# A change to a kernel

A Trainium2 kernel in Tile. Each change is traced through the code before it is run; then its result is given, and at the end why.

## The inputs

From the reference program:

~~~python
D_MODEL = 1024
BATCH = 1
SEQ = 1024
DEPTH = 1
CHUNK = 64
P_DIM = 256
SB_HEAD_DIM = 64
SB_WIDTH = 3 * D_MODEL // 8
SB_HEADS = SB_WIDTH // SB_HEAD_DIM
SB_QBLOCK = 128
ML_HEADS = 4
ML_WIDTH = 3 * D_MODEL // 8
ML_HEAD_DIM = ML_WIDTH // ML_HEADS
CONV_K = 4
SGU_WIDTH = D_MODEL - SB_WIDTH - ML_WIDTH
SGU_GROUPS = 4
SGU_GROUP_DIM = SGU_WIDTH // SGU_GROUPS
SGU_BLOCK = 128
IN_SPLITS = (SB_WIDTH, SB_WIDTH, SB_WIDTH, ML_WIDTH, ML_WIDTH, ML_WIDTH, ML_WIDTH, ML_HEADS, ML_HEADS, SGU_WIDTH, SGU_WIDTH)
N_IN = 3 * SB_WIDTH + 4 * ML_WIDTH + 2 * ML_HEADS + 2 * SGU_WIDTH
N_GROUPS = 4
EXPERTS_PER_GROUP = 8
N_EXPERTS = N_GROUPS * EXPERTS_PER_GROUP
TOP_K = 2
D_EXPERT = D_MODEL // 4
MOE_BLOCK = 512
EPS = 1e-6
kernel_name = "hymba_style_sb_mlstm_gmlp_hmoe_ple"
F32 = jnp.float32
~~~

The reference program's inputs, by name, type and shape:

~~~text
x: float32 [1, 1024, 1024]
p: float32 [1, 1, 1024, 256]
norm1_g: float32 [1, 1024]
w_in: float32 [1, 1024, 3208]
conv_w: float32 [1, 4, 768]
conv_b: float32 [1, 768]
igate_b: float32 [1, 4]
fgate_b: float32 [1, 4]
mnorm_g: float32 [1, 384]
sb_out_g: float32 [1, 384]
sgu_ln_g: float32 [1, 256]
sgu_ln_b: float32 [1, 256]
sgu_w: float32 [1, 4, 128, 128]
sgu_b: float32 [1, 4, 128]
sgu_out_g: float32 [1, 256]
w_out: float32 [1, 1024, 1024]
norm2_g: float32 [1, 1024]
router_gw: float32 [1, 1024, 4]
router_gb: float32 [1, 4]
router_ew: float32 [1, 1024, 32]
router_eb: float32 [1, 32]
w_gate: float32 [1, 32, 1024, 256]
w_up: float32 [1, 32, 1024, 256]
w_down: float32 [1, 32, 256, 1024]
ple_norm_g: float32 [1, 1024]
ple_gate_w: float32 [1, 1024, 1024]
ple_proj_w: float32 [1, 256, 1024]
final_g: float32 [1024]
~~~

## The kernel

This version passes the check below. Parts that the changes do not touch are left out, as marked.

~~~python
import math
from contextlib import ExitStack
import concourse.bass as bass
import concourse.tile as tile
from concourse import mybir
from concourse.bass import ds
from concourse.masks import make_identity
from concourse._compat import with_exitstack
F32 = mybir.dt.float32
F16 = mybir.dt.float16
I32 = mybir.dt.int32
AF = mybir.ActivationFunctionType
OP = mybir.AluOpType
AX = mybir.AxisListType
PSUM = bass.MemoryType.PSUM
DRAM = bass.MemoryType.DRAM
P = 128
S = 1024
D = 1024
NT = S // P
KT = D // P
EPS = 1e-6
SW = 64.0
ISW = 1.0 / SW
# ... lines 25 to 27 left out
HM = 4
# ... lines 29 to 31 left out
NG = 4
# ... lines 33 to 35 left out
NE = 32
EPG = 8
DE = 256
CAP = 128
BIG = 1 << 20
ZCLAMP = 40.0
NB = WM + 8
DEBUG=0
NWS2 = 4
# ... lines 45 to 54 stand in the diff
def hybrid_kernel(ctx, tc, x, p, norm1_g, w_in, conv_w, conv_b, igate_b, fgate_b, mnorm_g, sb_out_g,
                  sgu_ln_g, sgu_ln_b, sgu_w, sgu_b, sgu_out_g, w_out, norm2_g,
                  router_gw, router_gb, router_ew, router_eb, w_gate, w_up, w_down,
                  ple_norm_g, ple_gate_w, ple_proj_w, final_g, out, dbg=None, stop=99):
    nc = tc.nc
    dbg = dbg or {}
    def pool(c, name, bufs=1, side="left", space=None):
        kw = {"space": space} if space is not None else {"side": side, "reuse_waits": "tile"}
        return c.enter_context(tc.tile_pool(name=name, bufs=bufs, **kw))
    const = pool(ctx, "const")
    dram = pool(ctx, "dram", space=DRAM)
    ps = pool(ctx, "ps", 1, space=PSUM)
    small = pool(ctx, "small", 4)
    jk = const.tile([P, D], F16, name="jk")
    turn = {}
    def bank(which, name, dt=F32, n=512):
        i = turn.get(which, 0)
        turn[which] = i + 1
        b = which[i % len(which)]
        return ps.tile([P, n], dt, tag="b" + b, name=name)
    def tap(name, view, src):
        if name in dbg:
            nc.sync.dma_start(view(dbg[name]), src)
    def rows(src, n):
        return bass.AP(tensor=src.tensor, offset=src.offset, ap=[[0, P], [1, n]])
    def rsq(ms, n, cnt, name, tag):
        a = small.tile([P, n], F32, name=name + "a", tag=tag + "a")
        nc.vector.tensor_scalar(a, ms, 1.0 / cnt, EPS, op0=OP.mult, op1=OP.add)
        r = small.tile([P, n], F32, name=name + "r", tag=tag + "r")
        nc.gpsimd.tensor_tensor(r, a, nhalf[:, :n], op=OP.pow)
        return r
    def rnorm(src, n, name, tag):
        ms = small.tile([P, 1], F32, name=name, tag=tag + "m")
        nc.scalar.activation(jk[:, :n], src, AF.Square, accum_out=ms)
        return rsq(ms, 1, n, name, tag)
    def split(hi, lo, src, scale):
        nc.scalar.activation(hi, src, AF.Copy, scale=scale)
        nc.vector.scalar_tensor_tensor(lo, src, scale, hi, op0=OP.mult, op1=OP.subtract)
    def mm3(o, a, w, first, last):
        nc.tensor.matmul(o, a[0], w[0], start=first, stop=False)
        nc.tensor.matmul(o, a[0], w[1], start=False, stop=False)
        nc.tensor.matmul(o, a[1], w[0], start=False, stop=last)
    nc.scalar.preload_act_table_set("natural_log_exp_and_others")
    nhalf = const.tile([P, 8], F32, name="nhalf")
    nc.vector.memset(nhalf, -0.5)
    ident = const.tile([P, P], F32, name="ident")
    make_identity(nc, ident)
    identh = const.tile([P, P], F16, name="identh")
    nc.vector.tensor_copy(identh, ident)
    negm = const.tile([P, P], F16, name="negm")
    nc.vector.memset(negm, 0.0)
    nc.gpsimd.affine_select(negm, negm, pattern=[[-1, P]], compare_op=OP.is_gt, fill=-60000.0,
                            base=0, channel_multiplier=1)
    wmask = const.tile([P, P], F32, name="wmask")
    nc.vector.memset(wmask, 0.0)
    nc.gpsimd.affine_select(wmask, wmask, pattern=[[1, P]], compare_op=OP.is_ge, fill=-1e30,
                            base=0, channel_multiplier=-1)
    tri = const.tile([P, P], F16, name="tri")
    nc.vector.memset(tri, 1.0)
    nc.gpsimd.affine_select(tri, tri, pattern=[[1, P]], compare_op=OP.is_gt, fill=0.0,
                            base=0, channel_multiplier=-1)
    ones = const.tile([P, P], F16, name="ones")
    nc.vector.memset(ones, 1.0)
# ... lines 118 to 125 stand in the diff
    zyc = dram.tile([S, WU], F32, name="zyc")
    mxd = dram.tile([NT * HM, P], F32, name="mxd")
# ... lines 128 to 134 stand in the diff
    def view(off, shape, dt):
        n = math.prod(shape[1:]) * (1 if dt == F16 else 2)
        v = arena[:, off // 2:off // 2 + n]
        if dt != F16:
            v = v.bitcast(dt)
        if len(shape) == 3:
            v = v.rearrange("p (a b) -> p a b", b=shape[2])
        if len(shape) == 4:
            v = v.rearrange("p (a b c) -> p a b c", b=shape[2], c=shape[3])
        return v
    class Slots:
        def __init__(self, **tags):
            self.tags, self.n = tags, dict.fromkeys(tags, 0)
        def tile(self, shape, dt, tag, name=None, bufs=None):
            offs = self.tags[tag]
            self.n[tag] += 1
            return view(offs[(self.n[tag] - 1) % len(offs)], shape, dt)
    hTh = view(0, [P, KT, S], F16)
    hTl = view(16384, [P, KT, S], F16)
# ... lines 154 to 158 left out
        for _ in range(n):
            nc.tensor.matmul(pz[:, :P], tri, ones, start=True, stop=True)
    def load_w(name, cols, tag="wst"):
# ... lines 162 to 164 left out
        parts = []
        def fetch():
            k0 = 2 * len(parts)
            if k0 == KT:
                return
            st = wp.tile([P, 2, NB], F32, tag)
# ... lines 171 to 176 left out
        for _ in wp.tags[tag]:
            fetch()
        return wh, wl, parts, fetch
    def split_w(W):
        def lo(h, l, st):
            nc.vector.scalar_tensor_tensor(l, st, SW, h, op0=OP.mult, op1=OP.subtract)
            W[3]()
        for n in range(KT // 2):
            if n:
                lo(*W[2][n - 1])
            h, l, st = W[2][n]
# ... lines 188 to 190 left out
    def proj(name, m, n, ops, halves=True):
# ... lines 192 to 199 left out
        sl = slice(half * 512, half * 512 + 512)
        return proj(name, m, 512, lambda k: ([w[:, k, c0:c0 + m] for w in W[:2]], (hTh[:, k, sl], hTl[:, k, sl])))
    def projN(name, W, n, t, halves=True):
        sl = slice(t * P, t * P + P)
# ... lines 204 to 217 left out
    at = pool(cA, "at", 2, "right")
# ... lines 219 to 223 left out
        sl = slice(half * 512, half * 512 + 512)
# ... lines 225 to 254 left out
        def load(t):
            xs[t] = xp.tile([P, D], F32, name=f"x{t}", tag="x")
            nc.sync.dma_start(xs[t], x[0, t * P:(t + 1) * P, :])
        def root(t):
            rs[t] = rnorm(xs[t], D, f"r1_{t}", "n1")
        def norm(t):
            nc.vector.scalar_tensor_tensor(xs[t], xs[t], rs[t], g1, op0=OP.mult, op1=OP.mult)
# ... lines 262 to 348 left out
        st = u2.tile([P, NG, 6], F32, name=f"st{i}", tag="st")
# ... lines 350 to 389 left out
        live = []
# ... lines 391 to 405 left out
        nc.scalar.activation(zr, zr, AF.Exp, scale=-1.0)
# ... lines 407 to 446 left out
        nc.scalar.activation(sg, sg, AF.Exp, scale=-1.0)
# ... lines 448 to 456 left out
        R = NT * HM
# ... lines 458 to 466 left out
        pt = bank("012", "grt")
# ... lines 468 to 482 left out
        pt = bank("012", "gre")
# ... lines 484 to 486 left out
        be = mi[:, HM + R:2 * R + HM]
# ... lines 488 to 492 left out
        pt = bank("012", "grm")
# ... lines 494 to 504 left out
        nc.scalar.activation(e3, m0, AF.Exp, scale=-1.0, bias=gb[:, 2:3])
        yield
        pt = bank("012", "grc")
# ... lines 508 to 513 left out
        def fetch(k):
            st = wp.tile([P, D], F32, "wo")
            nc.sync.dma_start(st, w_out[0, k * P:(k + 1) * P, :])
            return st
        live = [fetch(0), fetch(1)]
# ... lines 519 to 524 left out
        def __init__(self, h, i):
            self.h, self.i, self.n = h, i, (i + 1) * P
# ... lines 527 to 588 left out
        def norm(self):
            i = self.i
            r = rnorm(ya[:, i], WA, f"ra{i}", "na")
            yield
            nc.vector.scalar_tensor_tensor(ya[:, i], ya[:, i], r, gy[:, 0:WA], op0=OP.mult, op1=OP.mult)
            tap("y", lambda d: d[i * P:(i + 1) * P, 0:WA], ya[:, i])
    bc = lambda a, n: a.unsqueeze(2).to_broadcast([P, HM, n])
    v97 = lambda a: a[:, :HM * 97].rearrange("p (h d) -> p h d", d=97)
    class Rows:
        def __init__(self, c):
            self.c, self.sl, self.early, self.po = c, slice(c * P, c * P + P), c < 2, {}
        def tile(self, shape, tag, bufs=1):
            if self.early:
                return wp.tile(shape, F32, tag)
            return m3.tile(shape, F32, name=f"{tag}{self.c}", tag=tag, bufs=bufs)
        def bank(self, which, name):
            return bank("012" if self.early else which, name)
# ... lines 606 to 716 left out
        def out_mm(self, nh, j0=0, j1=KT):
# ... lines 718 to 722 left out
        def residual(self, nh):
# ... lines 724 to 726 left out
            ns = slice(nh * 512, nh * 512 + 512)
# ... lines 728 to 738 left out
        def normed(self):
            t = self.c
            nc.vector.scalar_tensor_tensor(self.xt, self.h2, self.r, g2, op0=OP.mult, op1=OP.mult)
            self.hl = o2.tile([P, 2, D], F16, name=f"hl{t}", tag="hl")
# ... lines 743 to 749 left out
        def hidden(self):
            t = self.c
            self.hT = o2.tile([P, 2, KT, P], F16, name=f"h2T{t}", tag="h2T", bufs=1)
            for a in range(2):
                pt = bank("67", f"h2t{t}{a}", F16, 1024)
                for k in range(KT):
                    nc.tensor.transpose(pt[:, k * P:(k + 1) * P], self.hl[:, a, k * P:(k + 1) * P], identh)
                (nc.vector.tensor_copy if a and t < NT - 1 else nc.scalar.copy)(self.hT[:, a], pt.rearrange("p (k t) -> p k t", t=P))
# ... lines 758 to 764 left out
        def route(self):
            t = self.c
            ls = small.tile([P, 36], F32, name=f"ls{t}", tag="ls")
            nc.vector.tensor_reduce(ls, self.pr.rearrange("p a n -> p n a"), axis=AX.X, op=OP.add)
            lt = small.tile([P, 36], F32, name=f"lt{t}", tag="lt")
            nc.vector.scalar_tensor_tensor(lt, ls, ISW, rb, op0=OP.mult, op1=OP.add)
            tap("lg", lambda d: d[self.sl, :], lt)
            sm = self.sm = lambda n, name, dt=F32: small.tile([P, n], dt, name=f"{name}{t}", tag=name)
            gl = lt[:, 0:4]
            gm = sm(1, "gm")
            nc.vector.tensor_reduce(gm, gl, axis=AX.X, op=OP.max)
            eq = sm(4, "eq")
            nc.vector.scalar_tensor_tensor(eq, gl, gm, wi, op0=OP.is_equal, op1=OP.mult)
            top = sm(1, "top")
            nc.vector.tensor_reduce(top, eq, axis=AX.X, op=OP.max)
            nc.vector.tensor_scalar(eq, eq, top, -1e30, op0=OP.is_lt, op1=OP.mult)
            self.lt, self.gm, self.eq = lt, gm, eq
        def choose(self):
            t, sm, lt, eq = self.c, self.sm, self.lt, self.eq
            el = lt[:, 4:36]
            em = sm(NE, "em")
            nc.vector.tensor_tensor(em.rearrange("p (g e) -> p g e", e=EPG), el.rearrange("p (g e) -> p g e", e=EPG),
                                    eq.unsqueeze(2).to_broadcast([P, 4, EPG]), op=OP.add)
            mx = sm(8, "mx")
# ... lines 789 to 799 stand in the diff
        def weights(self):
            t, sm, mx = self.c, self.sm, self.mx
            gx = sm(4, "gx")
            nc.vector.tensor_scalar(gx, self.lt[:, 0:4], self.gm, None, op0=OP.subtract)
            gs = sm(1, "gs")
            nc.scalar.activation(gx, gx, AF.Exp, accum_out=gs)
            dx = sm(1, "dx")
            nc.vector.tensor_tensor(dx, mx[:, 1:2], mx[:, 0:1], op=OP.subtract)
            nc.scalar.activation(dx, dx, AF.Exp)
            dn = sm(1, "den")
            nc.vector.scalar_tensor_tensor(dn, dx, 1.0, gs, op0=OP.add, op1=OP.mult)
            nc.vector.reciprocal(dn, dn)
            nc.vector.tensor_scalar(vf32[:, t, 0, 2:3], dn, ISW, None, op0=OP.mult)
            nc.vector.scalar_tensor_tensor(vf32[:, t, 1, 2:3], dx, ISW, dn, op0=OP.mult, op1=OP.mult)
        def slots(self, which="4"):
            t, sm = self.c, self.sm
            before = T[t - 1] if t else None
            both = bank(which, f"ppos{t}")
            pp_ = both[:, :NE]
            nc.tensor.matmul(pp_, tri, self.Mh, start=True, stop=False)
            nc.tensor.matmul(pp_, ones, Macc, start=False, stop=True)
            if before:
                before.count(both[:, NE:NE + 2])
            at = sm(2, "at")
# ... lines 824 to 827 left out
            slot = sm(NE, "slot")
# ... lines 829 to 838 left out
        def send(self):
# ... lines 840 to 843 left out
            for k in range(2):
                nc.gpsimd.tensor_copy(si[:, k:k + 1], sf[:, k:k + 1])
                s_ = nc.gpsimd.indirect_dma_start(
# ... lines 847 to 851 left out
    def projections():
# ... lines 853 to 860 left out
        W = load_w(*jobs[0][:2])
        for _ in split_w(W):
# ... lines 863 to 891 left out
        done = 0
# ... lines 893 to 948 left out
    ready = [view(o, [P, 2 * D], F32) for o in (0, 8192, 16384, 24576, 32768)]
    gpool = Slots(gh=(40960, 49152), gl=(57344, 65536))
    m3 = pool(cM, "m3", 1)
    cO = ExitStack()
    o2 = pool(cO, "o2", 2, "right")
    lo = pool(cO, "lo", 1, "right")
    o3 = pool(cO, "o3", 2, "right")
    g2 = lo.tile([P, D], F32, name="g2")
    wr = lo.tile([P, KT, 2, 36], F16, name="wr")
    rb = lo.tile([P, 36], F32, name="rb")
    T[0].load_x()
    T[1].load_x()
    nc.gpsimd.dma_start(g2, rows(norm2_g, D))
    wrs = view(65536, [P, KT, 36], F32)
    nc.sync.dma_start(wrs[:, :, 0:4], router_gw[0].rearrange("(k q) n -> q k n", q=P))
    nc.sync.dma_start(wrs[:, :, 4:36], router_ew[0].rearrange("(k q) n -> q k n", q=P))
    split(wr[:, :, 0], wr[:, :, 1], wrs, SW)
    nc.gpsimd.dma_start(rb[:, 0:4], rows(router_gb, 4))
    nc.gpsimd.dma_start(rb[:, 4:36], rows(router_eb, 32))
    fill = view(69632, [P, NE * S // P // 4, 4], I32)
    nc.gpsimd.memset(fill, 0)
    nc.gpsimd.memset(fill[:, :, 0:2], BIG)
    for a in range(4):
        nc.gpsimd.dma_start(tab.rearrange("(a q r) c -> a q r c", q=P, a=4)[a], fill)
    wi = lo.tile([P, 4], F32, name="wi")
    nc.gpsimd.iota(wi, pattern=[[-1, 4]], base=4, channel_multiplier=0, allow_small_or_imprecise_dtypes=True)
    ei = lo.tile([P, NE], F32, name="ei")
    nc.gpsimd.iota(ei, pattern=[[1, NE]], base=0, channel_multiplier=0, allow_small_or_imprecise_dtypes=True)
# ... lines 977 to 983 stand in the diff
    nc.gpsimd.iota(places, pattern=[[1, P]], base=-S, channel_multiplier=0, allow_small_or_imprecise_dtypes=True)
    marked = lo.tile([P, 2, 2, P], F16, name="marked")
    seen = lo.tile([P, 2], F32, name="seen")
    nc.vector.memset(seen, 0.0)
    tok = lo.tile([P, NT], F16, name="tok")
    nc.gpsimd.iota(tok, pattern=[[P, NT]], base=0, channel_multiplier=1, allow_small_or_imprecise_dtypes=True)
# ... lines 990 to 995 stand in the diff
        def __init__(self, e, w, g, wx=None, tb=None, xg=None):
            self.e, self.w, self.g, self.wx, self.tb, self.xg = e, w, g, wx, tb, xg
            self.st, self.slot, self.xT = [None] * 3, [None] * 3, None
            self.ids = head[:, e:e + 1] if e in (0, 1) else None
        def fetch(self, slot, a, q=nc.sync):
            self.slot[a] = slot
            self.st[a] = slot.rearrange("p (k n) -> p k n", k=KT if a < 2 else 2)
            q.dma_start(self.st[a], self.w[a].rearrange("(k q) n -> q k n", q=P))
        def free(self, a, now=True):
            if now and self.e != "o":
                ready.append(self.slot[a])
        def split_g(self, a, half=None):
            if a == 0 and not half:
                self.gw = [self.g.tile([P, KT, 2 * DE], F16, name=f"g{p_}{self.e}", tag=f"g{p_}") for p_ in "hl"]
            cs = slice(a * DE, (a + 1) * DE)
            ks = slice(0, KT) if half is None else slice(half * 4, half * 4 + 4)
            split(self.gw[0][:, ks, cs], self.gw[1][:, ks, cs], self.st[a][:, ks], SW)
            self.free(a, half != 0)
        def split_d(self):
            if self.e == "o":
                self.dw = [self.g.tile([P, KT, 2 * DE], F16, name=f"d{p_}o", tag=f"g{p_}").rearrange("p k n -> p (k n)")
                           [:, :2 * D].rearrange("p (k n) -> p k n", k=2) for p_ in "hl"]
# ... lines 1018 to 1020 left out
                self.dw = [self.wx.tile([P, 2, D], F16, name=f"d{p_}{self.e}", tag=f"d{p_}", bufs=NDW) for p_ in "hl"]
            split(self.dw[0], self.dw[1], self.st[2], SW)
            self.free(2)
        def gather(self):
            if self.ids is None:
                self.ids = self.tb[:, 0:1]
            nc.gpsimd.indirect_dma_start(
                out=self.xg.rearrange("p a k n -> p (a k n)"), out_offset=None, in_=hn2s,
                in_offset=bass.IndirectOffsetOnAxis(ap=self.ids, axis=0),
                bounds_check=S - 1, oob_is_err=False)
        def room(self):
            return self.wx.tile([P, 2, KT, P], F16, name=f"xT{self.e}", tag="xT", bufs=1)
        def turned(self):
            self.xT = self.xT or self.room()
            for a in range(2):
                pt = bank("01", f"xt{self.e}{a}", F16, 1024)
                for k in range(KT):
                    nc.tensor.transpose(pt[:, k * P:(k + 1) * P], self.xg[:, a, k], identh)
                (nc.vector.tensor_copy if a else nc.scalar.copy)(self.xT[:, a], pt.rearrange("p (k t) -> p k t", t=P))
        def up(self, a=None):
            if not a:
                self.pg = bank("23", f"pg{self.e}")
            cs = slice(0, 2 * DE) if a is None else slice(a * DE, a * DE + DE)
            for k in range(KT):
                mm3(self.pg[:, cs], (self.xT[:, 0, k], self.xT[:, 1, k]), (self.gw[0][:, k, cs], self.gw[1][:, k, cs]),
                    k == 0, k == KT - 1)
        def act(self):
            sg_ = self.wx.tile([P, DE], F32, name=f"sgl{self.e}", tag="sgl", bufs=1)
            nc.scalar.activation(sg_, self.pg[:, :DE], AF.Silu, scale=ISW)
            self.hm = self.wx.tile([P, DE], F32, name=f"hm{self.e}", tag="hm")
            nc.vector.scalar_tensor_tensor(self.hm, self.pg[:, DE:], ISW, sg_, op0=OP.mult, op1=OP.mult)
        def hidden(self):
            ph = bank("4", f"ph{self.e}")
            for k in range(2):
                nc.tensor.transpose(ph[:, k * P:(k + 1) * P], self.hm[:, k * P:(k + 1) * P], ident)
            self.hT = self.wx.tile([P, 2, 2, P], F16, name=f"hT{self.e}", tag="hT")
            split(self.hT[:, 0], self.hT[:, 1], ph[:, :2 * P].rearrange("p (k t) -> p k t", t=P), 1.0)
        def down(self):
            self.pd = []
            for nh in range(2):
                ns = slice(nh * 512, nh * 512 + 512)
                pd = bank("56", f"pd{self.e}{nh}")
# ... lines 1063 to 1065 left out
                self.pd.append(pd)
        def scaled(self):
            self.yo = self.wx.tile([P, D], F32, name=f"yo{self.e}", tag="yo", bufs=1 if self.e == "o" else NYO)
            for nh, pd in enumerate(self.pd):
                nc.scalar.activation(self.yo[:, nh * 512:nh * 512 + 512], pd, AF.Copy, scale=self.tb.bitcast(F32)[:, 2:3])
        def scatter(self):
            s_ = nc.gpsimd.indirect_dma_start(
                out=ys, out_offset=bass.IndirectOffsetOnAxis(ap=self.tb[:, 1:2], axis=0),
                in_=self.yo, in_offset=None, bounds_check=2 * S - 1, oob_is_err=False)
            if self.e != "o":
                for o in ysc:
                    tc.declare_no_dep(s_.ins, o.ins, reason="distinct rows")
                ysc.append(s_)
        def run(self):
            for a in range(2):
                self.fetch(self.wx.tile([P, 2 * D], F32, name="wst", tag="wst"), a)
                self.split_g(a)
            self.gather()
            for f in (self.turned, self.up, self.act, self.hidden):
                f()
            self.fetch(self.wx.tile([P, 2 * D], F32, name="wst", tag="wst"), 2)
            for f in (self.split_d, self.down, self.scaled, self.scatter):
# ... lines 1088 to 1093 stand in the diff
            parts += [(e + 2, 0), (e + 2, 1)]
        if e:
# ... lines 1096 to 1101 stand in the diff
            E[e].fetch(ready.pop(0), a, q)
    feed(len(ready))
    def at_(c, f, *a):
        if 0 <= c < NT:
            getattr(T[c], f)(*a)
    with tc.manual_schedule(engines=FOUR):
        T[0].turned()
        T[2].decay()
        T[2].load_y()
        for s in range(2, NT + 1):
            at_(s, "scores")
            at_(s - 1, "turned")
            at_(s + 1, "load_y")
            at_(s - 2, "out_mm", 0)
            at_(s - 3, "normed")
            at_(s - 3, "parted")
            if s > 2:
                at_(s - 1, "load_x")
            at_(s, "reads")
            at_(s - 4, "hidden")
            at_(s - 2, "residual", 0)
            at_(s - 2, "out_mm", 1)
            at_(s - 5, "weights")
            at_(s, "scale")
            for i in HALVES.get(s, ()):
                E[i // 4].split_g(i % 4 // 2, i % 2)
# ... lines 1128 to 1160 left out
        nc.gpsimd.dma_start(h2s[T[n].sl, :], T[n].h2)
        T[n - 1].choose()
        T[n].hidden()
# ... lines 1164 to 1168 left out
        last = bank("2", "last")[:, 0:2]
        T[n].count(last)
        nc.vector.tensor_tensor(head, seen, last, op=OP.add)
        cO.close()
        cM.close()
        cR.close()
        fg, g3 = yaf[:, 0:D], yaf[:, D:2 * D]
        ws3 = pool(ctx, "ws3")
        kept, spare = [], [ws3.tile([P, 2 * D], F32, name=f"ws3{i}") for i in range(3)]
# ... lines 1178 to 1197 stand in the diff
        assert NX == 3
        spare[3:3] = [ws2.tile([P, 2 * D], F32, name=f"ws2{i}") for i in range(NWS2)]
        ready[0:0] = spare[:EARLY]
        feed(EARLY)
        for e in range(2):
            E[e].xg = xgs[e]
        E[0].gather()
        E[1].gather()
        ready[0:0] = spare[EARLY:]
        feed(len(spare) - EARLY, nc.gpsimd)
        for t in (n - 2, n - 1, n):
            T[t].weights()
            T[t].send()
        counts()
# ... lines 1212 to 1224 stand in the diff
                        more.tb = ovc.tile([P, 4], I32, name="tbo")
# ... lines 1226 to 1447 stand in the diff
        'ple_norm_g', 'ple_gate_w', 'ple_proj_w', 'final_g']
_OUTS = [((1, 1024, 1024), 'float32')]
def kernel(**inputs):
    import numpy as _np
    import concourse.bacc as _bacc
    import concourse.tile as _tile
    from concourse import mybir as _mybir
    from concourse.bass_utils import run_bass_kernel_spmd as _run
    nc = _bacc.Bacc("TRN2", target_bir_lowering=False, num_devices=1)
    arrays, args = {}, []
    for name in _INS:
        a = _np.ascontiguousarray(inputs[name])
        arrays[f"in_{name}_dram"] = a
        args.append(nc.dram_tensor(f"in_{name}_dram", a.shape, _mybir.dt.from_np(a.dtype), kind="ExternalInput").ap())
    for i, (shape, dtype) in enumerate(_OUTS):
        dt = _mybir.dt.from_np(_np.dtype(dtype))
        args.append(nc.dram_tensor(f"out_{i}_dram", shape, dt, kind="ExternalOutput").ap())
# ... lines 1465 to 1469 left out
~~~

## The check

Each version is built for the chip and then run in the instruction-level simulator with its race detector on. The run must end, and the outputs must be finite and agree with the reference within bounds. A version can fail by a data race, a semaphore race, a deadlock, NaN or inf, wrong values, a read of memory that it has not written, or a refusal by the build. The simulator fills memory that was never written with NaN and refuses most reads of bytes that still belong to an earlier tile. Tile gives a tile its slot at its first write; tiles of one tag take their slots in the order in which the code first writes them, while other ready work may be reordered; a deadlock over slots is found when the kernel is built. The race detector takes semaphore waits and drains, with what follows from them, as order. Queue order serves between TensorE's matmuls and transposes, except in the row-tile case below; on another engine it does not order a compute instruction's write after an earlier compute instruction's read, whatever the distance. It also counts as data races, when nothing orders them, two engines on one PSUM bank and 32-partition quadrant, reads included; two matmuls from different row tiles of one tiling mode into one bank and quadrant; and two Pool instructions in which different Q7 cores both read or both write the same 16 partitions, the cores being counted from each operand's start partition. A wait on an engine's compute instruction covers its earlier compute instructions. Most reads of SBUF or PSUM bytes last written under another tensor's name are refused, padding included.

## Change 1, to the kernel above

~~~diff
--- before.py
+++ after.py
@@ -45,10 +45,37 @@
 NWS3 = 4
 EARLY = 7
 NX = 3
-SEQ = 30
+SEQ = 31
 NDW = 2
-NYO = 3
-KEEP = lambda e: min(8, max(0, (e - 2) // 4))
+NYO = 2
+GW = {7: (0, 1), 8: (2, 3), 9: (4,)}
+GLAG = 1
+RANK = 4
+SETS = (9, 30)
+TILES = ((11, 13), (14, 16), (17, 19), (21, 23), (25, 27))
+AFTER = (9, 12, 14, 19, 23, 28, 30)
+from collections import defaultdict
+_p = defaultdict(list)
+def add(k, *ops): _p[k] += ops
+for t, (L, C) in enumerate(TILES):
+    add((L, "turned"), ("load", t))
+    add((L + 1, "hidden"), ("add", t), ("embed", t))
+    add((L + 1, "gate"), ("norm", t))
+    add((C, "up"), ("turned", t))
+    for i in range(2):
+        add((C + i, "mm"), ("mm", t, i))
+        add((C + i, "gate"), ("gate", t, i), ("square", t, i))
+    add((C + 2, "up"), ("out", t))
+add((30, "turned"), ("load", 5))
+add((31, "up"), ("embed", 5), ("add", 5))
+add((31, "turned"), ("norm", 5), ("turned", 5), ("mm", 5, 0))
+add((31, "hidden"), ("load", 6, 1), ("gate", 5, 0), ("square", 5, 0))
+add((NE, 0), ("mm", 5, 1, "4", "2"), ("load", 7, 0, 0), ("embed", 6), ("add", 6), ("norm", 6), ("gate", 5, 1), ("square", 5, 1))
+add((NE, 1), ("turned", 6), ("out", 5), ("mm", 6, 0, "4", "3"), ("embed", 7), ("add", 7), ("gate", 6, 0), ("square", 6, 0), ("norm", 7))
+add((NE, 2), ("mm", 6, 1, "7", "2"), ("turned", 7), ("gate", 6, 1), ("square", 6, 1))
+add((NE, 3), ("mm", 7, 0, "4", "3"), ("out", 6), ("gate", 7, 0), ("square", 7, 0), ("mm", 7, 1, "7", "2"), ("gate", 7, 1), ("square", 7, 1), ("out", 7))
+PLAN = dict(_p)
+KEEP = lambda e: min(8, max(0, e - 2))
 HALVES = {3: (0,), 4: (1,), 5: (2,), 6: (3,), 7: (4, 5), 8: (6, 7)}
 FOUR = {mybir.EngineType.PE, mybir.EngineType.Activation, mybir.EngineType.DVE, mybir.EngineType.Pool}
 @with_exitstack
@@ -118,8 +145,9 @@
     one1 = const.tile([P, 1], F32, name="one1")
     nc.vector.memset(one1, 1.0)
     COLS = const.tile([P, 4, NT, HM], F32, name="COLS")
-    gates = const.tile([P, 2, NT, HM], F32, name="gates")
-    vec = const.tile([P, 64], F32, name="vec")
+    gv = const.tile([P, 2, 64], F32, name="gv")
+    gates = gv[:, 0].rearrange("p (q t h) -> p q t h", q=2, h=HM)
+    vec = gv[:, 1]
     zqk = dram.tile([2 * WM, S], F32, name="zqk")
     zvb = dram.tile([S, HM * (DM + 1)], F32, name="zvb")
     zob = dram.tile([S, WM], F32, name="zob")
@@ -128,7 +156,7 @@
     dcd = dram.tile([NT * HM, 1], F32, name="dcd")
     hn2s = dram.tile([S, 2 * D], F16, name="hn2s")
     h2s = dram.tile([S, D], F32, name="h2s")
-    pps = dram.tile([S, D], F32, name="pps")
+    perm = dram.tile([S, 4], I32, name="perm")
     tab = dram.tile([S * NE, 4], I32, name="tab")
     ys = dram.tile([2 * S, D], F32, name="ys")
     arena = pool(ctx, "arena").tile([P, 36 * S], F16, name="arena")
@@ -789,11 +817,14 @@
             nc.vector.max(mx, em)
             ix = sm(8, "ix", mybir.dt.uint32)
             nc.vector.max_index(ix, mx, em)
-            xf = sm(2, "xf")
-            nc.vector.tensor_copy(xf, ix[:, 0:2])
+            xf = sm(3, "xf")
+            nc.vector.tensor_copy(xf[:, 0:2], ix[:, 0:2])
             self.M = [sm(NE, "M1"), sm(NE, "M2")]
             for k in range(2):
                 nc.vector.tensor_scalar(self.M[k], ei, xf[:, k:k + 1], None, op0=OP.is_equal)
+            key = xf[:, 2:3]
+            nc.vector.tensor_reduce(key, xf[:, 0:2], axis=AX.X, op=OP.max)
+            nc.vector.tensor_scalar(LE[:, t], ei, key, None, op0=OP.is_ge)
             self.Mh = sm(NE, "Mh", F16)
             nc.vector.tensor_tensor(self.Mh, self.M[0], self.M[1], op=OP.add)
             self.mx = mx
@@ -977,7 +1008,7 @@
     vals = const.tile([P, NT, 2, 4], I32, name="vals")
     for k in range(2):
         nc.gpsimd.iota(vals[:, :, k, 0], pattern=[[P, NT]], base=0, channel_multiplier=1)
-        nc.gpsimd.iota(vals[:, :, k, 1], pattern=[[P, NT]], base=k * S, channel_multiplier=1)
+        nc.gpsimd.iota(vals[:, :, k, 1], pattern=[[2 * P, NT]], base=k, channel_multiplier=2)
     nc.gpsimd.memset(vals[:, :, :, 3:4], 0)
     vf32 = vals.bitcast(F32)
     places = lo.tile([P, P], F16, name="places")
@@ -990,6 +1021,7 @@
     head = const.tile([P, 2], I32, name="head")
     Macc = const.tile([P, NE], F16, name="Macc")
     nc.vector.memset(Macc, 0.0)
+    LE = gv.bitcast(F16).rearrange("p a (t e) -> p (a t) e", e=NE)
     sc = []
     ysc = []
     class Expert:
@@ -1088,6 +1120,19 @@
                 f()
     E = [Expert(e, (w_gate[0, e], w_up[0, e], w_down[0, e]), gpool) for e in range(NE)]
     yaf = ya.rearrange("p t n -> p (t n)")
+    class GateW:
+        def __init__(self):
+            self.st, self.slot = [None] * 5, [None] * 5
+        def fetch(self, slot, a, q=nc.sync):
+            self.slot[a] = slot
+            k = KT if a < 4 else 2
+            src = ple_gate_w[0][:, a * DE:(a + 1) * DE] if a < 4 else ple_proj_w[0]
+            self.st[a] = slot.rearrange("p (k n) -> p k n", k=k)
+            q.dma_start(self.st[a], src.rearrange("(k q) n -> q k n", q=P))
+        def split(self, a, hi, lo):
+            split(hi, lo, self.st[a], SW)
+            ready.append(self.slot[a])
+    E.append(GateW())
     parts = [(0, 0), (0, 1), (1, 0), (1, 1), (0, 2)]
     for e in range(NE):
         if e + 2 <= SEQ:
@@ -1096,6 +1141,7 @@
             parts += [(e, 2)]
         if SEQ <= e < NE - 1:
             parts += [(e + 1, 0), (e + 1, 1)]
+        parts += [(NE, a) for a in GW.get(e, ())]
     def feed(n, q=nc.sync):
         for _ in range(n):
             e, a = parts.pop(0)
@@ -1178,20 +1224,29 @@
         if NWS3 > 3:
             spare.append(pool(ctx, "ws4").tile([P, 2 * D], F32, name="ws4"))
         ws2 = pool(ctx, "ws2", 1, "right")
-        c5 = ExitStack()
         xgp = pool(ctx, "xgp", 1, "right")
         tabs = xgp.tile([P, NE, 4], I32, name="tabs")
-        cnt = xgp.tile([1, NE], F32, name="cnt")
+        cnt = xgp.tile([1, 2, NE], F32, name="cnt")
         mxi = xgp.tile([1, 1], I32, name="mxi")
         cnti = xgp.tile([1, NE], I32, name="cnti")
         mxc = xgp.tile([1, 1], F32, name="mxc")
+        done = xgp.tile([P, NE + 1], F32, name="done")
+        order = xgp.tile([P, NT, 4], I32, name="order")
+        nc.gpsimd.memset(cnt, 0.0)
+        nc.gpsimd.memset(done[:, 0:1], 0.0)
+        for t in range(NT - 1):
+            nc.gpsimd.memset(cnt[:, 1, AFTER[t]:AFTER[t] + 1], float(S * P * (t + 1)))
         def counts():
-            pcn = bank("2", "pcn")[:, :NE]
-            nc.tensor.matmul(pcn, ones, Macc, start=True, stop=True)
-            nc.vector.tensor_copy(cnt, pcn[0:1])
-            nc.vector.tensor_reduce(mxc, cnt, axis=AX.X, op=OP.max)
-            nc.vector.tensor_copy(cnti, cnt)
+            pcn = bank("2", "pcn")[:, :2 * NE]
+            nc.tensor.matmul(pcn[:, :NE], ones, Macc, start=True, stop=True)
+            for t in range(NT):
+                nc.tensor.matmul(pcn[:, NE:], ones, LE[:, t], start=(t == 0), stop=(t == NT - 1))
+            nc.vector.tensor_copy(cnt[:, 0], pcn[0:1, :NE])
+            nc.vector.scalar_tensor_tensor(cnt[:, 1], pcn[0:1, NE:], float(-S), cnt[:, 1], op0=OP.mult, op1=OP.add)
+            nc.vector.tensor_reduce(mxc, cnt, axis=AX.XY, op=OP.max)
             nc.vector.tensor_copy(mxi, mxc)
+            nc.vector.tensor_copy(cnti, cnt[:, 0])
+            nc.vector.tensor_copy(done[:, 1:], pcn[:, NE:])
             nc.gpsimd.dma_start(tabs, tab[0:P * NE].rearrange("(q e) c -> q e c", e=NE))
         xgs = [xgp.tile([P, 2, KT, P], F16, name=f"xg{i}") for i in range(NX - 1)]
         xgs.append(yaf[:, 2 * D:].bitcast(F16).rearrange("p (a k n) -> p a k n", a=2, k=KT))
@@ -1212,13 +1267,19 @@
     def at_e(e, f, *a):
         if 0 <= e < NE:
             getattr(E[e], f)(*a)
-    over = nc.values_load(mxi, min_val=0, max_val=S)
+    over = nc.values_load(mxi, min_val=0, max_val=S * S)
     with tc.If(over > CAP):
         with tc.tile_pool(name="ovc", bufs=1, side="right") as ovc:
+            late = ovc.tile([1, 1], F32, name="late")
+            nc.vector.tensor_reduce(late, cnt[:, 1], axis=AX.X, op=OP.max)
+            least = ovc.tile([1, S // CAP], I32, name="least")
+            nc.gpsimd.iota(least, pattern=[[CAP, S // CAP]], base=0, channel_multiplier=0)
+            nc.vector.tensor_scalar(least[:, 0:1], late, 0.0, float(S), op0=OP.is_le, op1=OP.mult)
             with tc.For_i(0, NE) as e:
-                with tc.For_i(1, S // CAP) as b:
+                with tc.For_i(0, S // CAP) as b:
                     n_e = nc.values_load(cnti[:, ds(e, 1)], min_val=0, max_val=S)
-                    with tc.If(n_e > b * CAP):
+                    n_b = nc.values_load(least[:, ds(b, 1)], min_val=0, max_val=S)
+                    with tc.If(n_e > n_b):
                         sq = lambda w: w[0, ds(e, 1)].rearrange("o k n -> (o k) n")
                         more = Expert("o", (sq(w_gate), sq(w_up), sq(w_down)), ovc, ovc, None, xgs[-1])
                         more.xT = more.room()
@@ -1226,222 +1287,186 @@
                         nc.gpsimd.dma_start(more.tb, tab.rearrange("(b q e) c -> b q e c", q=CAP, e=NE)
                                             [ds(b, 1), :, ds(e, 1), :].rearrange("b q e c -> q (b e c)"))
                         more.run()
-    wx = pool(c5, "wx", 2, "right")
+    wx = pool(ctx, "wx", 2, "right")
     for e in range(NE):
         E[e].tb, E[e].xg, E[e].wx = tabs[:, e], xgs[e % NX], wx
     def refill(e):
-        while len(kept) < KEEP(e) and ready:
+        while retired[0] < KEEP(e) and ready:
+            retired[0] += 1
             kept.append(ready.pop(0))
         feed(min(len(ready), len(parts)))
+    retired = [0]
     def slot():
         return (kept or ready).pop(0)
-    h3s = []
-    def load_h3(t, q=nc.sync):
-        h3 = ((hp, pin, pws)[t // 2] if t < 6 else Y[1]).rearrange("p (t n) -> p t n", t=2)[:, t % 2]
-        q.dma_start(h3, h2s[t * P:(t + 1) * P, :])
-        h3s.append(h3)
-    pg_ = []
-    def gate_w(nh, n, *parts):
-        if n == 0 and "h" in parts:
-            pg_.append([gpool.tile([P, KT, 2 * DE], F16, name=f"pg{a}{nh}", tag=f"g{a}") for a in "hl"])
-        hi, lo = (w[:, :, n * DE:(n + 1) * DE] for w in pg_[nh])
-        if "h" in parts:
-            nc.scalar.activation(hi, pst[2 * nh + n].rearrange("p (k n) -> p k n", k=KT), AF.Copy, scale=SW)
-        if "l" in parts:
-            nc.vector.scalar_tensor_tensor(lo, pst[2 * nh + n].rearrange("p (k n) -> p k n", k=KT), SW, hi, op0=OP.mult, op1=OP.subtract)
-    ptr = {}
-    def embed_t(g):
-        ptr[g] = bank("27", f"ptr{g}")
-        for i in range(4):
-            nc.tensor.transpose(ptr[g][:, i * P:(i + 1) * P], pin[:, (4 * g + i) * P:(4 * g + i + 1) * P], ident)
-    def embed_split(g):
-        pt = ptr[g].rearrange("p (t k n) -> p t k n", t=2, k=2)
-        split(pT[:, 2 * g:2 * g + 2, 0], pT[:, 2 * g:2 * g + 2, 1], pt, 1.0)
+    def ranks():
+        R.s = slot()
+        f = R.s.bitcast(F16).rearrange("p (a t e) -> p a t e", a=8, e=NE)
+        R.own, R.acc = f[:, 0, :NT], f[:, 1, :NT]
+        nc.vector.tensor_copy(R.own[:, :, 0:1], LE[:, :, 0:1])
+        nc.vector.tensor_tensor(R.own[:, :, 1:], LE[:, :, 1:], LE[:, :, :-1], op=OP.subtract)
+        nc.gpsimd.memset(R.acc[:, 0], 0.0)
+        for t in range(1, NT):
+            nc.gpsimd.tensor_tensor(R.acc[:, t], R.acc[:, t - 1], R.own[:, t - 1], op=OP.add)
+    def ranked():
+        pk = bank("7", "rank")[:, :NT * NE]
+        nc.tensor.matmul(pk, tri, R.own.rearrange("p t e -> p (t e)"), start=True, stop=False)
+        nc.tensor.matmul(pk, ones, R.acc.rearrange("p t e -> p (t e)"), start=False, stop=True)
+        w = R.s[:, D:D + NT * NE].rearrange("p (t e) -> p t e", e=NE)
+        nc.vector.tensor_tensor(w, pk.rearrange("p (t e) -> p t e", e=NE),
+                                done[:, :NE].unsqueeze(1).to_broadcast([P, NT, NE]), op=OP.add)
+        nc.vector.tensor_tensor(w, w, R.own, op=OP.mult)
+        R.at = R.s[:, D + NT * NE:D + NT * NE + NT]
+        nc.vector.tensor_reduce(R.at, w, axis=AX.X, op=OP.add)
+        R.pos = R.s.bitcast(I32)[:, 3 * D // 2:3 * D // 2 + NT]
+    def reorder():
+        sent = []
+        for t in range(NT):
+            nc.gpsimd.tensor_copy(R.pos[:, t:t + 1], R.at[:, t:t + 1])
+            s_ = nc.gpsimd.indirect_dma_start(
+                out=perm, out_offset=bass.IndirectOffsetOnAxis(ap=R.pos[:, t:t + 1], axis=0), in_=vals[:, t, 0, :], in_offset=None)
+            for o in sent:
+                tc.declare_no_dep(s_.ins, o.ins, reason="distinct rows")
+            sent.append(s_)
+        kept.append(R.s)
+        nc.gpsimd.dma_start(order, perm.rearrange("(t q) c -> q t c", q=P))
+    class R:
+        pass
+    W = E[NE]
+    def gate_w(a):
+        nh, n = a // 2, a % 2
+        if n == 0:
+            pg_.append([slot().bitcast(F16).rearrange("p (k n) -> p k n", k=KT) for _ in "hl"])
+        W.split(a, *(w[:, :, n * DE:(n + 1) * DE] for w in pg_[nh]))
+    def proj_w():
+        pw.append(slot().bitcast(F16).rearrange("p (a k n) -> p a k n", a=2, k=2))
+        W.split(4, pw[0][:, 0], pw[0][:, 1])
+    pg_, pw, sets = [], [], []
+    def new_set():
+        a, b, c = (slot() for _ in range(3))
+        sets.append(((a[:, :D], a[:, D:]), b, c[:, :D].bitcast(F16).rearrange("p (a k t) -> p a k t", a=2, k=KT), c[:, D:]))
+    outs = []
     class Gate:
         def __init__(self, t):
-            self.t, self.sl = t, slice(t * P, t * P + P)
-        def embed_mm(self, nh):
-            ns = slice(nh * 512, nh * 512 + 512)
-            if nh == 0:
-                self.pq = pqs[self.t % 5]
-            pd = bank("47", f"ppd{self.t}{nh}")
-            for k in range(2):
-                mm3(pd, (pT[:, self.t, 0, k], pT[:, self.t, 1, k]), (pw[:, 0, k, ns], pw[:, 1, k, ns]), k == 0, k == 1)
-            nc.scalar.activation(self.pq[:, ns], pd, AF.Copy, scale=ISW)
-        def load(self, q=nc.sync):
-            t = self.t
-            if t > 1:
-                load_h3(t, nc.gpsimd)
-            self.h3 = h3s[t]
-            self.y0 = (Y + pst + Y[:1])[t].rearrange("p (k n) -> p k n", k=2)
-            q.dma_start(self.y0, ys.rearrange("(k s) n -> s k n", k=2)[self.sl])
+            self.t = t
+        def rows(self, out, src):
+            nc.gpsimd.indirect_dma_start(out=out, out_offset=None, in_=src,
+                                         in_offset=bass.IndirectOffsetOnAxis(ap=order[:, self.t, 0:1], axis=0),
+                                         bounds_check=S - 1, oob_is_err=False)
+        def load(self, s=0, n=None):
+            assert len(ysc) > (AFTER + (NE - 1,))[self.t]
+            h, self.y0, self.hT, self.gt = sets[s]
+            self.h3 = h[self.t % 2 if n is None else n]
+            self.pin = wx.tile([P, 2 * P], F32, name=f"pin{self.t}", tag="pin", bufs=1)
+            self.rows(self.h3, h2s)
+            self.rows(self.pin, p[0, 0])
+            self.rows(self.y0, ys.rearrange("(s k) n -> s (k n)", k=2))
         def add(self):
             for a in range(2):
-                nc.vector.tensor_tensor(self.h3, self.h3, self.y0[:, a], op=OP.add)
-            tap("h3", lambda d: d[self.sl, :], self.h3)
-            self.r = rnorm(self.h3, D, f"rg{self.t}", "n3")
+                nc.vector.tensor_tensor(self.h3, self.h3, self.y0[:, a * D:(a + 1) * D], op=OP.add)
+            ms = small.tile([P, 1], F32, name=f"ms{self.t}", tag="ms")
+            nc.scalar.activation(jk, self.h3, AF.Square, accum_out=ms)
+            self.r = rsq(ms, 1, D, f"rg{self.t}", "n3")
         def norm(self):
-            self.hn = g5.tile([P, D], F32, name=f"hn{self.t}", tag="hn")
+            self.hn = self.y0[:, :D]
             nc.vector.scalar_tensor_tensor(self.hn, self.h3, self.r, g3, op0=OP.mult, op1=OP.mult)
+        def embed(self):
+            pt = bank("01", f"ptr{self.t}")[:, :2 * P]
+            for k in range(2):
+                nc.tensor.transpose(pt[:, k * P:(k + 1) * P], self.pin[:, k * P:(k + 1) * P], ident)
+            self.pT = wx.tile([P, 2, 2, P], F16, name=f"pT{self.t}", tag="pT")
+            split(self.pT[:, 0], self.pT[:, 1], pt.rearrange("p (k t) -> p k t", k=2), 1.0)
         def turned(self):
-            t = self.t
-            self.hT = g5.tile([P, 2, KT, P], F16, name=f"h3T{t}", tag="h3T")
             for k0 in range(0, KT, 4):
-                pt = bank("01", f"h3t{t}{k0}")
+                pt = bank("01", f"h3t{self.t}{k0}")
                 for k in range(4):
                     nc.tensor.transpose(pt[:, k * P:(k + 1) * P], self.hn[:, (k0 + k) * P:(k0 + k + 1) * P], ident)
                 split(self.hT[:, 0, k0:k0 + 4], self.hT[:, 1, k0:k0 + 4], pt.rearrange("p (k t) -> p k t", t=P), 1.0)
-        def mm(self, nh):
-            if nh == 0:
-                self.gt = g5.tile([P, D], F32, name=f"gt{self.t}", tag="gt")
-            self.pg = bank("2356", f"pgt{self.t}{nh}")
+        def mm(self, nh, be="4", bg="7"):
+            ns = slice(nh * 512, nh * 512 + 512)
+            self.pd = bank(be, f"ppd{self.t}{nh}")
+            for k in range(2):
+                mm3(self.pd, (self.pT[:, 0, k], self.pT[:, 1, k]), (pw[0][:, 0, k, ns], pw[0][:, 1, k, ns]), k == 0, k == 1)
+            self.pg = bank(bg, f"pgt{self.t}{nh}")
             for k in range(KT):
                 mm3(self.pg, (self.hT[:, 0, k], self.hT[:, 1, k]), (pg_[nh][0][:, k], pg_[nh][1][:, k]), k == 0, k == KT - 1)
         def gate(self, nh):
             ns = slice(nh * 512, nh * 512 + 512)
             nc.scalar.activation(self.gt[:, ns], self.pg, AF.Tanh, scale=0.5 * ISW)
-            nc.vector.scalar_tensor_tensor(self.gt[:, ns], self.gt[:, ns], 1.0, self.pq[:, ns], op0=OP.add, op1=OP.mult)
-            nc.vector.scalar_tensor_tensor(self.h3[:, ns], self.gt[:, ns], 0.5, self.h3[:, ns], op0=OP.mult, op1=OP.add)
+            nc.vector.scalar_tensor_tensor(self.gt[:, ns], self.gt[:, ns], 1.0, self.pd, op0=OP.add, op1=OP.mult)
+            nc.vector.scalar_tensor_tensor(self.h3[:, ns], self.gt[:, ns], 0.5 * ISW, self.h3[:, ns], op0=OP.mult, op1=OP.add)
         def square(self, nh):
             if nh == 0:
                 self.sq = small.tile([P, 2], F32, name=f"sq{self.t}", tag="sq")
             nc.scalar.activation(jk[:, :512], self.h3[:, nh * 512:nh * 512 + 512], AF.Square,
                                  accum_out=self.sq[:, nh:nh + 1])
         def out(self):
-            if self.t < NT - 1:
-                r = rnorm(self.h3, D, f"rf{self.t}", "n4")
-                nc.vector.scalar_tensor_tensor(self.gt, self.h3, r, fg, op0=OP.mult, op1=OP.mult)
-                nc.sync.dma_start(out[0, self.sl, :], self.gt)
-                return
-            self.square(1)
             nc.vector.tensor_tensor(self.sq[:, 0:1], self.sq[:, 0:1], self.sq[:, 1:2], op=OP.add)
             r = rsq(self.sq[:, 0:1], 1, D, f"rf{self.t}", "n4")
-            for nh in range(2):
-                ns = slice(nh * 512, nh * 512 + 512)
-                nc.vector.scalar_tensor_tensor(self.gt[:, ns], self.h3[:, ns], r, fg[:, ns], op0=OP.mult, op1=OP.mult)
-                (nc.scalar if nh else nc.sync).dma_start(out[0, self.sl, ns], self.gt[:, ns])
+            nc.vector.scalar_tensor_tensor(self.h3, self.h3, r, fg, op0=OP.mult, op1=OP.mult)
+            s_ = nc.gpsimd.indirect_dma_start(
+                out=out[0], out_offset=bass.IndirectOffsetOnAxis(ap=order[:, self.t, 0:1], axis=0), in_=self.h3, in_offset=None)
+            for o in outs:
+                tc.declare_no_dep(s_.ins, o.ins, reason="distinct rows")
+            outs.append(s_)
     G = [Gate(t) for t in range(NT)]
-    def at_g(t, f, *a):
-        if 0 <= t < NT:
+    def plan(e, point):
+        for f, t, *a in PLAN.get((e, point), ()):
             getattr(G[t], f)(*a)
-    def load_pg(q, n):
-        q.dma_start(pst[n].rearrange("p (k n) -> p k n", k=KT),
-                    ple_gate_w[0][:, n * DE:(n + 1) * DE].rearrange("(k q) n -> q k n", q=P))
     with tc.manual_schedule(engines=FOUR):
         nc.scalar.activation(jk[:, :1], vf32[:, n, 1, 2:3], AF.Silu)
         E[0].turned()
         E[2].gather()
         E[0].split_d()
-        for e in range(SEQ):
+        for e in range(NE):
             refill(e)
-            at_e(e - 2, "scatter")
+            if e <= SEQ:
+                at_e(e - 2, "scatter")
             at_e(e + NX, "gather")
+            if e == RANK:
+                ranks()
+            if e == RANK + 1:
+                reorder()
+                nc.gpsimd.dma_start(fg, rows(final_g, D))
+                nc.gpsimd.dma_start(g3, rows(ple_norm_g, D))
             E[e].up()
+            plan(e, "up")
+            if e >= SEQ:
+                at_e(e - 1, "down")
+                E[e].split_d()
             E[e].act()
-            E[e + 1].turned()
+            if e >= SEQ:
+                at_e(e - 1, "scaled")
+                at_e(e - 1, "scatter")
+            at_e(e + 1, "turned")
+            plan(e, "turned")
             E[e].hidden()
+            plan(e, "hidden")
+            if e == RANK:
+                ranked()
             if e + 2 <= SEQ:
                 E[e + 2].split_g(0)
                 E[e + 2].split_g(1)
-            at_e(e - 1, "down")
-            if e:
-                E[e].split_d()
-            at_e(e - 1, "scaled")
-        for e in range(SEQ, NE):
-            refill(e)
-            if e == SEQ:
-                E[e - 2].scatter()
-            at_e(e + NX, "gather")
-            if e == NE - 2:
-                pin, pws, hp, *pst = [slot() for _ in range(7)]
-                nc.gpsimd.dma_start(pin.rearrange("p (t n) -> p t n", t=NT), p[0, 0].rearrange("(t q) n -> q t n", q=P))
-                nc.gpsimd.dma_start(pws.rearrange("p (k n) -> p k n", k=2),
-                                    ple_proj_w[0].rearrange("(k q) n -> q k n", q=P))
-            if e == NE - 1:
-                load_h3(0, nc.gpsimd)
-                nc.gpsimd.dma_start(g3, rows(ple_norm_g, D))
-                load_pg(nc.gpsimd, 0)
-            if e == SEQ:
-                E[e].up()
-                E[e - 1].down()
-            else:
-                E[e].up(0)
-                E[e].up(1)
-            E[e].split_d()
-            E[e].act()
-            if e == SEQ:
-                E[e - 1].scaled()
-                E[e - 1].scatter()
-            at_e(e + 1, "turned")
-            E[e].hidden()
-            at_e(e + 1, "split_g", 0)
-            if e == NE - 1:
-                pw = slot().bitcast(F16).rearrange("p (a k n) -> p a k n", a=2, k=2)
-                pT = slot().bitcast(F16).rearrange("p (t a k n) -> p t a k n", t=NT, a=2, k=2)
-                embed_t(0)
-                embed_t(1)
-                split(pw[:, 0], pw[:, 1], pws.rearrange("p (k n) -> p k n", k=2), SW)
-            E[e].down()
-            E[e].scaled()
-            E[e].scatter()
-            at_e(e + 1, "split_g", 1)
-        Y = [slot() for _ in range(3)]
-        load_pg(nc.gpsimd, 1)
-        G[0].load(nc.gpsimd)
-        load_pg(nc.gpsimd, 2)
-        load_pg(nc.gpsimd, 3)
-        load_h3(1, nc.gpsimd)
-        G[1].load(nc.gpsimd)
-        for g in range(4):
-            if g > 1:
-                embed_t(g)
-            embed_split(g)
-        G[2].load(nc.gpsimd)
-        c5.close()
-        pqp = pool(ctx, "pqp", 1, "right")
-        pqs = [xg.rearrange("p a k n -> p (a k n)").bitcast(F32) for xg in xgs[:-1]][:5]
-        pqs += [pqp.tile([P, D], F32, name=f"pq{n}") for n in range(5 - len(pqs))]
-        g5 = pool(ctx, "g5", 2, "right")
-        gate_w(0, 0, "h", "l")
-        G[0].embed_mm(0)
-        G[0].embed_mm(1)
-        gate_w(0, 1, "h", "l")
-        G[1].embed_mm(0)
-        G[1].embed_mm(1)
-        G[2].embed_mm(0)
-        G[0].add()
-        G[2].embed_mm(1)
-        G[3].embed_mm(0)
-        G[3].embed_mm(1)
-        G[0].norm()
-        G[4].embed_mm(0)
-        G[0].turned()
-        gate_w(1, 0, "h", "l")
-        gate_w(1, 1, "h", "l")
-        G[4].embed_mm(1)
-        G[1].add()
-        G[1].norm()
-        nc.gpsimd.dma_start(fg, rows(final_g, D))
-        for t in range(NT + 1):
-            at_g(t + 3, "load")
-            at_g(t - 1, "gate", 1)
-            at_g(t, "mm", 0)
-            at_g(t - 1, "out")
-            if t:
-                at_g(t + 4, "embed_mm", 0)
-            if t:
-                at_g(t + 2, "add")
-                at_g(t + 1, "turned")
-            at_g(t, "gate", 0)
-            if t == NT - 1:
-                G[t].square(0)
-            at_g(t, "mm", 1)
-            if t:
-                at_g(t + 4, "embed_mm", 1)
-            else:
-                G[1].turned()
-                G[2].add()
-            at_g(t + 2, "norm")
+            elif e < NE - 1:
+                E[e + 1].split_g(0)
+                E[e + 1].split_g(1)
+            if e < SEQ:
+                plan(e, "mm")
+                at_e(e - 1, "down")
+                if e:
+                    E[e].split_d()
+                for a in GW.get(e - GLAG, ()):
+                    gate_w(a) if a < 4 else proj_w()
+                if e in SETS:
+                    new_set()
+                plan(e, "gate")
+                at_e(e - 1, "scaled")
+            plan(e, "end")
+        plan(NE, "pre")
+        E[NE - 1].down()
+        E[NE - 1].scaled()
+        E[NE - 1].scatter()
+        for n in range(20):
+            plan(NE, n)
 _INS = ['x', 'p', 'norm1_g', 'w_in', 'conv_w', 'conv_b', 'igate_b', 'fgate_b', 'mnorm_g', 'sb_out_g',
         'sgu_ln_g', 'sgu_ln_b', 'sgu_w', 'sgu_b', 'sgu_out_g', 'w_out', 'norm2_g',
         'router_gw', 'router_gb', 'router_ew', 'router_eb', 'w_gate', 'w_up', 'w_down',
~~~

### Trace

1. The diff, hunk by hunk.
   - Constants: SEQ 31, NYO 2, new GW, AFTER, TILES, PLAN, and KEEP grows one slot per expert.
   - `gates` and `vec` become halves of `gv`; DRAM `pps` goes and `perm` comes.
   - `choose` adds `key` and `LE[:, t]`. `vals` column 1 becomes 2·token+k. `LE` aliases `gv` as F16.
   - `GateW` joins `E` as entry 32, with five parts in the feed list.
   - `counts` uses PSUM b2 for 64 columns and adds `cnt[:, 1]`, `done`, `order`.
   - The overflow branch starts at b = 0 with thresholds `least`.
   - The tail is rewritten: `ranks`, `ranked`, `reorder`, slot-based weights and sets, `Gate` with indirect loads and stores, and one expert loop interleaved with PLAN.

2. Is the `LE` view the right size? `gv` holds 2·64 fp32, which is 256 F16 per partition, or 8 tiles of 32. `"p a (t e) -> p (a t) e"` gives steps 128, 32, 1 and lies within the tile. `gates` and `vec` lose their bytes once `choose` runs. Their last reads are in left-out lines, so nothing is concluded from them.

3. Is `cnt` right? It is memset on Pool, then `cnt[:, 1] = -1024·count + 1024·128·(t+1)` at the AFTER entries. At entry 9, a count of at least 128 gives at most 0. A shortfall gives at least 1024, above CAP, so the branch is taken. The largest value is 917504, below S·S. With `late` at most 0, `least[0]` is 1024 and b = 0 is skipped. With `late` positive it is 0, and every non-empty expert runs beforehand. This closes for both kinds of data.

4. Do the two groups in b2 disturb each other? The Macc matmul starts and stops before the LE group starts. Its bits may be cleared, but nothing adds to it later; the Trainium skill's PSUM page says the clear touches bits and not data. The DVE instructions each take one PSUM input. Closed.

5. Do slots suffice? There are 5 arena views, 4 `ws3`/`ws4` and 4 `ws2`, so 13. Retired slots at e=3..10 are 1..8.
   - e=4: `ranks` takes one, leaving 1. e=5: one more retires and `R.s` returns, giving 3.
   - e=8: 6 kept, `gate_w(0)` takes 2, leaving 4. e=9: 5, `gate_w(2)` takes 2 and `new_set` 3, leaving 0. e=10: 1, `proj_w` takes it.
   - Feed: at refill(8), 7 slots circulate and W0, W1, 10.0, 10.1, 8.2 are needed, so 5 of 7. At refill(9), 11.0, 11.1, 9.2, W4 are fed, while W2 and W3 are already out.
   - At e=30, 30.2 and 31.2 are out, 3 are ready, `split_d` frees one, and `new_set` takes 3.
   `slot()` never meets an empty list.

6. Do the loads read `ys` rows that exist? Load 0 at e=11 follows `scatter` of 9, so `ysc` holds 10 > 9. Loads 1 to 4: 13>12, 16>14, 20>19, 24>23. Load 5 at e=30: 29>28. Load 6 at e=31 follows scatter(30): 31>30. Load 7: 32>31. Step 3's count condition covers which rows are complete. Row 2·token+k matches `"(s k) n -> s (k n)"`.

7. Is the permutation right? `R.own` is LE minus its left neighbour, one at `key`. `tri` is strict, so it gives an exclusive rank within the tile; `R.acc` adds earlier tiles and `done[:, :NE]` adds earlier experts. `R.s` regions in fp32 words are own 0–127, acc 256–383, w 1024–1279, at 1280–1287 and pos 1536–1543, which are disjoint. `reorder` reads `vals[:, t, 0, :]`, whose four columns are written by iota, `weights` and memset. Closed.

8. Do set buffers clash? t=0 loads at 11 and turns at 13, with mm at 13 and 14 and out at 15. t=1 loads at 14 into y0, already turned, and h[1]. It turns at 16, after mm(0,1) at 14. In (NE, 0), load 7 takes `pin` (one buffer) before embed 6 is written. Its Pool DMA waits for PE's transposes of pin 6; those need b0 or b1 and load 6, neither of which is behind load 7 on Pool. No cycle.

9. Are PSUM banks taken in an order that the engine queues can serve? Each bank is a tag with one slot (`ps` has bufs 1).
   - Middle trip, e=13: `E[13].hidden()` uses b4 first. Then `plan(13, "mm")` writes ppd00 in b4, and `plan(13, "gate")` reads it. The next b4 user is `E[14].hidden()`. The order is served.
   - e=31: `plan(e, "mm")` sits under `if e < SEQ`, so the last expert uses other points. PLAN gives `add((31, "turned"), ("norm", 5), ("turned", 5), ("mm", 5, 0))`. The defaults are `be="4", bg="7"`, so ppd50 is written in b4 and pgt50 in b7.
   - The next statement is `E[e].hidden()`, with `ph = bank("4", ...)`. Its first transpose needs the b4 slot.
   - ppd50's last reader is in `gate(5, 0)`: `nc.vector.scalar_tensor_tensor(self.gt[:, ns], self.gt[:, ns], 1.0, self.pd, ...)`. PLAN puts that at `(31, "hidden")`, run after `E[31].hidden()`.

10. Can gate(5, 0) overtake? The block is `tc.manual_schedule(engines=FOUR)`, covering PE, Activation, DVE and Pool, so each keeps written order. Activation has the `split` of `ph` (Copy into hT) before gate's Tanh. DVE has the `lo` half of that split before gate's `scalar_tensor_tensor`. Both split instructions read `ph`. The cycle is:
   - PE's transposes into ph31 wait for the release of ppd50.
   - That release waits for gate(5, 0) on DVE.
   - DVE's gate stands behind the split of ph31, which waits for PE's transposes. Activation's Tanh is blocked in the same way.
   Could ph31 take another bank? `which` is the one-letter string "4", so `i % 1` is always 0. No.

11. Do the NE points repeat this? mm(5,1,"4","2") follows gate(5,0), mm(6,0,"4","3") follows gate(5,1), and mm(6,1,"7","2") follows gate(6,0). mm(7,0,"4","3") and mm(7,1,"7","2") likewise follow gates on those banks. Only trip 31 is crossed.

12. Weighing. The cycle over b4 in trip 31 depends on no data and no timing. It is a slot cycle that the build finds before anything runs. The unseen last reads of `gates` and `vec` are only a possible fault and would show later. The forecast is a deadlock over the b4 slot, between ppd50 and ph31.

Verdict before the run: it deadlocks (chance of passing: 7 in 100).

### Result

The version deadlocked.

~~~text
DeadlockException: Deadlock detected!
Tile ph31_10546 (needed by I-10547, InstMatmult from kernel.py::1087) is waiting for a slot of tag 'b4' of pool 'ps' (bufs=1); all of that tag's slots are held by ppd50_10514.
If the tiles on a line above must be live at the same time, raise bufs= for their tag or give some of them another tag.
  line 1490, in kernel: with _tile.TileContext(nc) as tc:
~~~

## Trying a fix

Steps 9 and 10 found this fault. The message names their pair in pool `ps`: `ph31_10546`, needed by I-10547, waits for tag `b4` (bufs=1), held by `ppd50_10514`. A repair must take `ppd50` off that tag. `b2` serves: `act` of expert 31 has already read `pg31`.

~~~diff
--- before.py
+++ after.py
@@ -69,5 +69,5 @@
 add((30, "turned"), ("load", 5))
 add((31, "up"), ("embed", 5), ("add", 5))
-add((31, "turned"), ("norm", 5), ("turned", 5), ("mm", 5, 0))
+add((31, "turned"), ("norm", 5), ("turned", 5), ("mm", 5, 0, "2"))
 add((31, "hidden"), ("load", 6, 1), ("gate", 5, 0), ("square", 5, 0))
 add((NE, 0), ("mm", 5, 1, "4", "2"), ("load", 7, 0, 0), ("embed", 6), ("add", 6), ("norm", 6), ("gate", 5, 1), ("square", 5, 1))
~~~

With `ppd50` in `b2`, `ph31` finds `b4` free and the splits run before `gate(5, 0)`. `pgt51`, the next user of `b2`, is written after that gate in every queue, and `b7` stays with `pgt50`. No tile or byte is added. The remaining risk is a fault hidden by the build stop: the unseen last reads of `gates` and `vec`, or the new indirect transfers. The printed tail shows no other crossing, so a pass is likelier than not. Chance of passing: 77 in 100.

The patched version passed the check.

The pass confirms that the deadlock is gone and shows no second fault; the patched version was not run on a chip. The patch cures the fault and gives up no part of the change. "A repair must take `ppd50` off that tag" is too strong: the code also allows moving `("mm", 5, 0)` to `(31, "hidden")`, before `("gate", 5, 0)`, though no run tested that.

## Why change 1 failed

The deciding rule comes from the code: each PSUM tag has one slot (`bufs=1`), and `tc.manual_schedule(engines=FOUR)` keeps written order on PE, Activation and DVE. A tile's last reader must therefore not stand, in its own queue, behind an instruction that waits, directly or through another queue, for the next tile of its bank. Before the change, `embed_mm` followed its matmuls at once with an Activation copy into `self.pq`, and no expert's `hidden` came between them.

On a chip. The build stops while the instructions are being ordered, so no program exists and nothing reaches a chip.

The trace in hindsight. The forecast before the run was right, by the real cause. Steps 9 and 10 decided it: step 9 put `ppd50` before `ph31` in b4, and step 10 showed that neither DVE nor Activation can overtake.

Recounted, 13 slots, 8 retired, 917504 below 1048576, and the `ysc` lengths 10, 13, 16, 20, 24, 29, 31, 32 all hold.

Step 5 leaves out one thing. At e=30 the `elif e < NE - 1` branch calls `E[31].split_g` again after trip 29 already did, so two slots enter `ready` twice. The three that `new_set` takes first are still distinct, and the patched version keeps this and passes.

Step 2 rested on left-out lines for the last reads of `gates` and `vec`. The patched version has the same `LE` view, so that doubt is settled for the check.

To carry over. When PLAN-style entries interleave work with a manually ordered loop over one-slot PSUM tags, write out each bank's users in the edge trips. Check that no reader of a tile stands, on an engine whose order is fixed, behind an instruction that waits for the next tile of that bank. Issuing the last reader before everything that uses the next tile is enough, but it is not the only safe order.
